# A change to a kernel

A Trainium2 kernel in raw Bass. Each change is traced through the code before it is run; then its result is given, and at the end why.

## The inputs

From the reference program:

~~~python
D_MODEL = 1024
BATCH = 1
SEQ = 256
DEPTH = 2
HEAD_DIM = 64
HEADS_PER_GROUP = 8
DILATION_GROUPS = ((128, 1), (512, 4), (2048, 16))
N_GROUPS = len(DILATION_GROUPS)
N_ATTN_HEADS = N_GROUPS * HEADS_PER_GROUP
QKV_WIDTH = N_ATTN_HEADS * HEAD_DIM
ATTN_OUT = HEADS_PER_GROUP * HEAD_DIM
CONV_WIDTH = D_MODEL
CONV_K = 3
D_FF = ((8 * D_MODEL // 3) + 127) // 128 * 128
IN_WIDTH = 3 * QKV_WIDTH + 3 * CONV_WIDTH + 2 * D_MODEL
NUM_BUCKETS = 32
MAX_DISTANCE = 2048
BLOCK = 128
N_SUB = 3
EPS = 1e-6
NEG_INF = -1e30
DEPTH_2 = 1
CHUNK = 64
N_HEADS = 16
N_KV_HEADS = 4
WINDOW = 128
WINDOW_CHUNKS = WINDOW // CHUNK
N_BUCKETS = 32
MAX_DISTANCE_2 = 128
LRU_WIDTH = D_MODEL
LRU_BLOCKS = 16
LRU_BLOCK = LRU_WIDTH // LRU_BLOCKS
CONV_WIDTH_2 = 4
LRU_C = 8.0
D_FF_2 = 2816
RMS_EPS = 1e-6
Q_W = N_HEADS * HEAD_DIM
KV_W = N_KV_HEADS * HEAD_DIM
IN_W = Q_W + 2 * KV_W + 2 * LRU_WIDTH
N_BRANCHES = 2
NEG_INF_2 = -1e30
_drawn_inputs = setup_inputs
def setup_inputs(seed=0):
    out = dict(first_inputs(seed))
    for name, value in second_inputs(seed + 1).items():
        if name != "x":
            out[name + "_2"] = value
    return out
def setup_inputs(seed=0):
    import zlib
    import numpy as np
    out = dict(_drawn_inputs(seed))
    spreads = {}
    factors = {'rg_a_b_2': 4.374, 'attn_sinks_2': 8.0, 'ffn2_post_g_2': 3.552}
    for name, (base, spread) in spreads.items():
        noise = np.random.default_rng([zlib.crc32(name.encode()), seed]).standard_normal(out[name].shape)
        drawn = base * np.exp(spread * noise) if base else spread * noise
        out[name] = __import__('jax').numpy.asarray(drawn.astype(out[name].dtype))
    for name, factor in factors.items():
        out[name] = (out[name] * factor).astype(out[name].dtype)
    return out
~~~

## The kernel

This version passes the check below. Parts that the changes do not touch are left out, as marked.

~~~python
import math
from contextlib import ExitStack
import concourse.bass as bass
from concourse import mybir
F32 = mybir.dt.float32
F32R = mybir.dt.float32r
ALU = mybir.AluOpType
ACT = mybir.ActivationFunctionType
AX = mybir.AxisListType.X
P = 128
T = 256
D = 1024
# ... lines 13 to 22 left out
STAGES = ("ffn", "mix1", "ffn", "ffn", "mix1", "ffn", "ffn", "mix2", "ffn")
UNITS = {"ffn": 3 * NG, "mix1": 48, "mix2": 34}
# ... lines 25 to 44 left out
def is_up(s, k):
    return STAGES[s] == "ffn" and k not in [down_unit(i) for i in range(NG)]
def slot_tables():
    slot, prev, full, last = [], [], [], {}
    raws = [32, 32, 32]
    for s, kind in enumerate(STAGES):
        for k in range(UNITS[kind]):
            n = len(slot)
            if kind == "ffn" and k % 4 == 3 or kind != "ffn" and k == UNITS[kind] - 1:
# ... lines 54 to 63 left out
def ada_no(p, u):
    return u - 8 if p == 0 else 4 + (p - 1) * ADA_UNITS + u
def ffn_ada(s):
    if s == 0:
        units, twice = [(0, u) for u in range(8, 12)] + [(1, u) for u in range(12)], (1, 2, 3, 4, 5, 6)
    elif s in (2, 3):
# ... lines 70 to 78 left out
def stat_events():
# ... lines 80 to 85 left out
    return {e: i for i, e in enumerate(ev)}
# ... lines 87 to 92 left out
def build(nc, a, out):
    ctx = ExitStack()
    with ctx:
        def sb(name, shape, dt=F32, where=None):
            return (where or ctx).enter_context(nc.sbuf_tensor(name, shape, dt))
        def sem(name):
            return ctx.enter_context(nc.semaphore(name))
# ... lines 100 to 107 left out
        acc = sb("acc", [P, 3 * D])
# ... lines 109 to 118 left out
        ones = sb("ones", [P, 1])
# ... lines 120 to 129 left out
        nsink = sb("nsink", [P, 16])
# ... lines 131 to 136 left out
            S = sb("S", [P, 2, 768], F32, r)
# ... lines 138 to 147 left out
        with ExitStack() as r:
            oneh1 = sb("oneh1", [33, 3 * 384], F32, r)
            oneh2 = sb("oneh2", [32, 384], F32, r)
            relt1 = sb("relt1", [33, 24], F32, r)
            relt2 = sb("relt2", [32, 16], F32, r)
            lines = sb("lines", [16, 4, 384], F32, r)
# ... lines 154 to 178 left out
            ub_a = sb("ub_a", [P, KC, P], F32, r)
# ... lines 180 to 184 left out
        xc, gl, ra, ig, lt, lw = (acc[:, i * 512:(i + 1) * 512] for i in range(6))
# ... lines 186 to 198 left out
        PA = ctx.enter_context(nc.psum_tensor("PA", [P, 1024], F32))
        PB = ctx.enter_context(nc.psum_tensor("PB", [P, 1024], F32))
        PC = ctx.enter_context(nc.psum_tensor("PC", [P, 2048], F32))
        prod = [PA[:, 0:512], PA[:, 512:1024], PC[:, 1536:2048]]
        MOD = PB[:, 512:528]
        SC = PC[:, 0:1024]
        PT = PB[:, 0:768]
        OB = PC[:, 1024:1280]
        OT = PC[:, 1280:1536]
        RA = PB[:, 512:1024]
        RX = PC[:, 1536:2048]
        def pair(i):
            return PB if i % 2 else PA
# ... lines 212 to 216 left out
        ada_d, ada_p, ada_used = sem("ada_d"), sem("ada_p"), sem("ada_used")
# ... lines 218 to 222 left out
        xn_done, tn_done, ua_done, ud_done = sem("xn_done"), sem("tn_done"), sem("ua_done"), sem("ud_done")
        nh_done, nl_done = sem("nh_done"), sem("nl_done")
        mod_done, mods_rdy = sem("mod_done"), sem("mods_rdy")
# ... lines 226 to 234 left out
        in_full, rel_full, ones_rdy = sem("in_full"), sem("rel_full"), sem("ones_rdy")
        const_done, rowsT, vec_done, cs_done = sem("const_done"), sem("rowsT"), sem("vec_done"), sem("cs_done")
        lines_mm, lines_sb, lines_out = sem("lines_mm"), sem("lines_sb"), sem("lines_out")
        xc_done, rg_mm, gl_done = sem("xc_done"), sem("rg_mm"), sem("gl_done")
        lru_a, lru_v = sem("lru_a"), sem("lru_v")
        wrg_zero, wrg_full, sink_full = sem("wrg_zero"), sem("wrg_full"), sem("sink_full")
# ... lines 241 to 250 left out
        ffn2_v = [tuple([a[f"ffn{n}_w1_2"].rearrange("l (k p) f -> l p k f", p=P),
                         a[f"ffn{n}_w3_2"].rearrange("l (k p) f -> l p k f", p=P),
                         a[f"ffn{n}_w2_2"].rearrange("l (i f p) d -> l i p f d", p=P, f=2)])
# ... lines 254 to 262 left out
        def tail_banks(tail, wide):
            n, out_ = 0, []
            for kind, j in tail:
                if kind == "ya" and wide:
                    out_.append(PC[:, 0:1024])
# ... lines 268 to 290 left out
        def _(sp):
            def load(n, *srcs):
                if n >= 3:
                    sp.wait_ge(lo_done, n - 2)
                elif n == 1:
                    sp.wait_ge(ada_p, 3)
                else:
                    sp.wait_ge(ada_d, 3 + n // 2)
                dst = raw[:, n % 3, :].rearrange("p (k f) -> p k f", k=srcs[0].shape[1])
                w = srcs[0].shape[2]
                for g, src in enumerate(srcs):
                    sp.dma_start(dst[:, :, g * w:(g + 1) * w], src).then_inc(raw_full[n % 3], 16)
            def load_ada(unit):
                if unit is None:
                    return
                p, u = unit
                n = ada_no(p, u)
# ... lines 308 to 314 stand in the diff
            def ffn(s, g_v, u_v, d_v):
                b = BASE[s]
                mid, end = ffn_ada(s)
                def up(i, kh):
                    rows_, c = slice(4 * kh, 4 * kh + 4), slice(i * UC, (i + 1) * UC)
                    load(b + up_unit(i, kh), g_v[:, rows_, c], u_v[:, rows_, c])
                up(0, 0)
                up(0, 1)
                up(1, 0)
                up(1, 1)
                load(b + down_unit(0), d_v[0])
                for i in range(NG):
                    load_ada(mid[i])
                    if i + 2 < NG:
                        up(i + 2, 0)
                        up(i + 2, 1)
                    elif i + 2 == NG:
                        load(b + down_unit(NG - 1), d_v[NG - 1])
                    load_ada(end[i])
                    if i + 2 < NG:
                        load(b + down_unit(i + 1), d_v[i + 1])
            def tail(s, at, units, srcs, wo, ada):
                for n, (kind, j) in enumerate(units):
# ... lines 338 to 362 left out
            for u in range(8):
                c = u % 4
                if u >= 4:
                    if c % 2:
                        sp.wait_ge(ada_p, c // 2 + 1)
                    else:
                        sp.wait_ge(ada_d, c // 2 + 1)
                sp.dma_start(raw[:, c, :].rearrange("p (k f) -> p k f", k=KC),
                             ada_v[0][:, :, u * UC:(u + 1) * UC]).then_inc(raw_full[c], 16)
            for l in range(DEPTH):
                ffn(3 * l, wg_v[2 * l], wu_v[2 * l], wd_v[2 * l])
                mixer(3 * l + 1, l)
                ffn(3 * l + 2, wg_v[2 * l + 1], wu_v[2 * l + 1], wd_v[2 * l + 1])
            ffn(6, *[v[0] for v in ffn2_v[0]])
            for n, c in enumerate([5, 0, 1, 2, 3, 4, 6, 10, 7, 11, 8, 12, 9, 13]):
# ... lines 378 to 381 left out
            ffn(8, *[v[0] for v in ffn2_v[1]])
            for t in range(2):
                for h in range(2):
                    sp.wait_ge(x_done, x_ready(8, t, h))
                    sp.dma_start(out[t * P:(t + 1) * P, h * 512:(h + 1) * 512], x[:, t, h * 512:(h + 1) * 512])\
                        .then_inc(out_full, 16)
            sp.wait_ge(out_full, 64)
        @block.gpsimd
        def _(gp):
            gp.memset(ident[:, :], 0.0).then_inc(const_done, 1)
            gp.memset(ones[:, :], 1.0).then_inc(const_done, 1)
# ... lines 393 to 398 left out
            gp.memset(relt1[32:33, :], 1.0).then_inc(const_done, 1)
# ... lines 400 to 412 left out
            gp.wait_ge(lines_sb, 1)
            gp.dma_start(scr1.rearrange("(g h) n -> h g n", g=3), lines[0:8, 0:3, :]).then_inc(lines_out, 16)
            gp.dma_start(scr2[:, :], lines[0:16, 3, :]).then_inc(lines_out, 16)
            gp.dma_start(nsink[:, :], a["attn_sinks_2"].to_broadcast([P, 16])).then_inc(sink_full, 16)
            gp.wait_ge(lines_out, 32)
# ... lines 418 to 440 left out
            for g, name in enumerate(("rg_a_w_2", "rg_x_w_2")):
# ... lines 442 to 449 left out
        def _(act):
            A = nc.scalar.activation
            def split(n):
                act.wait_ge(raw_full[n % 3], RAW_FULL[n])
                if PREV[n] >= 0:
                    act.wait_ge(unit_done, PREV[n] + 1)
                A(parts_of(n)[0], raw[:, n % 3, :], ACT.Copy).then_inc(hi_done, 1)
# ... lines 457 to 474 left out
            def apply(Aq, t):
# ... lines 476 to 482 left out
                def evict(c):
                    return A(ub[:, c, :], PC[:, t * D + c * P:t * D + (c + 1) * P], ACT.Identity,
                             scale=gain[:, c:c + 1], bias=(z8 if shift is None else shift)[:, c:c + 1])
# ... lines 486 to 500 left out
            def change(s, between, behind):
                Aq = s + 1
                for t in range(2):
                    if s == 5:
                        row_std(("f", s, t), half_of(t), lambda h: act.wait_ge(x_done, x_ready(s, t, h)), 1.0)
                    if s >= 6:
                        row_std(("p", s, t), lambda h: PC[:, t * D + h * 512:t * D + (h + 1) * 512],
# ... lines 508 to 515 left out
            def ffn(s, fo):
                b = BASE[s]
                def silu(i, t):
                    if t:
                        after(b + up_unit(i, 1))
                    else:
                        act.wait_ge(gu0_done, fo * NG + i + 1)
                    A(sg[:, t, :], pair(i)[:, t * 512:t * 512 + UC], ACT.Silu).then_inc(sil_done, 1)
                def hidden(i):
                    act.wait_ge(hT_done, (fo * NG + i) * 2 + 2)
                    if i > 1:
                        after(b + down_unit(i - 2))
                    A(by_tile(hid(cH, i)), turned(i), ACT.Copy).then_inc(hH_done, 2)
                def hidden_tile(i, t):
                    act.wait_ge(hT_done, (fo * NG + i) * 2 + t + 1)
                    A(by_tile(hid(cH, i))[:, t], turned(i)[:, t], ACT.Copy).then_inc(hH_done, 1)
                split(b + 3)
                silu(0, 0)
                silu(0, 1)
                split(b + 4)
                for i in range(1, NG):
                    split(b + 3 * i + 2)
                    hidden(i - 1)
                    if i < NG - 1:
                        split(b + 3 * i + 3)
                        silu(i, 0)
                        silu(i, 1)
                        split(b + 3 * i + 4)
                if s < 8:
                    split(b + 33)
                silu(NG - 1, 0)
                silu(NG - 1, 1)
                A(spare[:, :], eps[:, 0:1], ACT.Sqrt)
                hidden_tile(NG - 1, 0)
                if s < 8:
                    split(b + 34)
                hidden_tile(NG - 1, 1)
# ... lines 553 to 576 left out
            def tail(s, at, units, banks, to_gate, gbias, mH, m32, n0, per_chunk):
                b = BASE[s] + at
                for n, (kind, j) in enumerate(units):
# ... lines 580 to 582 left out
                    if kind in ("ga", "gc"):
                        dst = to_gate(kind, j)
                        if gbias is None:
# ... lines 586 to 592 left out
                    elif kind == "yc":
# ... lines 594 to 611 left out
            for n, name in enumerate(("ffn1_pre_g_2", "ffn1_post_g_2", "mix_pre_g_2", "mix_post_g_2",
# ... lines 613 to 616 left out
            for n, name in enumerate(("conv_b_2", "rg_a_b_2", "rg_x_b_2", "lru_lambda_2")):
# ... lines 618 to 620 left out
            act.dma_start(oneh1[:, :], a["onehot_1"]).then_inc(rel_full, 16)
            act.dma_start(oneh2[:, :], a["onehot_2"]).then_inc(rel_full, 16)
            act.dma_start(relt1[0:32, :], a["rel_bias"]).then_inc(rel_full, 16)
            act.dma_start(relt2[:, :], a["rel_bias_2"]).then_inc(rel_full, 16)
            act.wait_ge(vec_done, 1)
            A(cs[:, :], vec[:, V_C:V_C + KC], ACT.Silu).then_inc(cs_done, 1)
            A(lamk[:, 0, :], vec[:, V_LAM:V_LAM + KC], ACT.Abs).then_inc(lam_a, 1)
            act.wait_ge(lam_a, 1)
            A(lamk[:, 1, :], lamk[:, 0, :], ACT.Exp, scale=-1.0).then_inc(lam_a, 1)
            act.wait_ge(lam_a, 2)
            A(lamk[:, 2, :], lamk[:, 1, :], ACT.Ln, bias=1.0).then_inc(lam_a, 1)
            A(lamk[:, 3, :], vec[:, V_LAM:V_LAM + KC], ACT.Relu, scale=-1.0).then_inc(lam_a, 1)
            act.wait_ge(const_done, 6)
# ... lines 634 to 641 stand in the diff
            def mixer(s, l):
                b = BASE[s]
                for n in range(6):
                    after(b + n)
                    if n % 2:
                        for t in range(2):
                            i = A(v1[:, t, n // 2 * 512:(n // 2 + 1) * 512], pair(1 - n // 2 % 2)[:, t * 512:(t + 1) * 512],
                                  ACT.Copy)
                        i.then_inc(v_done, 1)
                    split(b + n + 3)
                for n in range(12):
# ... lines 653 to 696 left out
            for l in range(DEPTH):
                s = 3 * l
                ffn(s, 2 * l)
# ... lines 700 to 702 left out
                ffn(s + 2, 2 * l + 1)
                change(s + 2, nothing, mixer_behind(s + 3))
            ffn(6, 4)
            change(6, nothing, lambda: split(BASE[7] + 2))
            b = BASE[7]
            for n in range(6):
# ... lines 709 to 711 left out
                elif n:
# ... lines 713 to 715 left out
            def lru(j, stage):
# ... lines 717 to 720 left out
                elif stage == 1:
# ... lines 722 to 764 left out
            ffn(8, 5)
            change(8, nothing, nothing)
        @block.vector
        def _(dve):
            V = nc.vector
            def split(n):
                dve.wait_ge(hi_done, n + 1)
                h, l = parts_of(n)
                V.tensor_tensor(l, raw[:, n % 3, :], h.bitcast(F32), ALU.subtract).then_inc(lo_done, 1)
            def after(n):
                dve.wait_ge(unit_done, n + 1)
            def ada_unit(col, slot, full, done):
                dve.wait_ge(raw_full[slot], full)
                w = raw[:, slot, :].rearrange("p (k f) -> p k f", k=KC)
                o = acc[:, col:col + UC]
                V.tensor_scalar(o, w[:, 0, :], cs[:, 0:1], None, ALU.mult)
                for k in range(1, KC):
                    dve.drain()
                    i = V.scalar_tensor_tensor(o, w[:, k, :], cs[:, k:k + 1], o, ALU.mult, ALU.add)
                i.then_inc(done, 1)
            def ada(unit):
                if unit is not None:
                    ada_unit(unit[1] * UC, 3, (ada_no(*unit) + 3) * 16, ada_used)
            def mods(p):
                l, s = divmod(p, 3)
                dve.wait_ge(mod_done, p + 1)
                V.tensor_tensor(modt[:, :], MOD, vec[:, l * 128 + s * 24:l * 128 + s * 24 + 16], ALU.add)
                dve.drain()
                g = V_NORM + l * 24 + s * 8
                V.scalar_tensor_tensor(nsc[:, :], modt[:, 8:16], 1.0, vec[:, g:g + KC], ALU.add, ALU.mult)\
                    .then_inc(mods_rdy, 1)
                dve.drain()
            def gates_in(p):
                dve.wait_ge(gate_mm, p + 1)
                dve.wait_ge(gb_full, (p + 1) * 16)
                V.tensor_tensor(gate_b[:, 0:512], PB[:, 0:512], gate_b[:, 0:512], ALU.add)
                V.tensor_tensor(gate_b[:, 512:1024], PB[:, 512:1024], gate_b[:, 512:1024], ALU.add)\
                    .then_inc(gate_rdy, 1)
            def recip(e):
                E = STAT[e]
                dve.wait_ge(std_done, E + 1)
                V.reciprocal(rstd[:, E:E + 1], rowsq[:, E, 3:4])
                dve.drain()
                return rstd[:, E:E + 1]
            def normed(Aq, t):
                xn = norm_tiles(Aq)[0]
# ... lines 811 to 816 stand in the diff
            def apply(Aq, t):
                ub = norm_tiles(Aq)[1]
                gain, shift = gains(Aq)
                dve.wait_ge(tn_done, 4 * Aq + 2 * t + 2)
                for c in range(4, KC):
                    src = PC[:, t * D + c * P:t * D + (c + 1) * P]
                    if shift is None:
                        i = V.tensor_scalar(ub[:, c, :], src, gain[:, c:c + 1], None, ALU.mult)
                    else:
                        i = V.tensor_scalar(ub[:, c, :], src, gain[:, c:c + 1], shift[:, c:c + 1], ALU.mult, ALU.add)
                    if c % 2:
                        i.then_inc(ud_done, 1)
                dve.drain()
# ... lines 830 to 834 left out
            def add_gated(s, t):
                for h in range(2):
                    xh = x[:, t, h * 512:(h + 1) * 512]
                    d_ready(dve, s, t, h)
                    dve.drain()
                    V.tensor_tensor(f1[:, :], PC[:, t * D + h * 512:t * D + (h + 1) * 512],
                                    gate_b[:, h * 512:(h + 1) * 512], ALU.mult)
                    dve.drain()
                    V.scalar_tensor_tensor(xh, f1[:, :], 1.0 if STAGES[s] == "mix1" else 0.5, xh,
                                           ALU.mult, ALU.add).then_inc(x_done, 1)
            def final_norm(t):
# ... lines 846 to 848 left out
                for h in range(2):
                    xh = x[:, t, h * 512:(h + 1) * 512]
                    V.scalar_tensor_tensor(xh, xh, rs, final_b[:, h * 512:(h + 1) * 512], ALU.mult, ALU.mult)\
                        .then_inc(x_done, 1)
            def add_postnorm(s, t):
# ... lines 854 to 856 left out
                for h in range(2):
                    xh = x[:, t, h * 512:(h + 1) * 512]
                    d_ready(dve, s, t, h)
                    dve.drain()
                    V.scalar_tensor_tensor(f1[:, :], PC[:, t * D + h * 512:t * D + (h + 1) * 512], rs,
                                           gate_b[:, h * 512:(h + 1) * 512], ALU.mult, ALU.mult)
                    dve.drain()
                    V.tensor_tensor(xh, xh, f1[:, :], ALU.add).then_inc(x_done, 1)
            def change(s, early, between, behind):
                Aq = s + 1
                for t in range(2):
# ... lines 868 to 875 left out
                    if s < 8:
                        normed(Aq, t)
                        if t == 0:
                            between()
                            if Aq < 6:
                                mods(Aq)
# ... lines 882 to 884 left out
            def ffn(s, fo, first=None):
                b = BASE[s]
                mid, end = ffn_ada(s)
                def mult(i, t):
                    dve.wait_ge(sil_done, (fo * NG + i) * 2 + t + 1)
                    V.tensor_tensor(hs[:, t, :], pair(i)[:, t * 512 + UC:(t + 1) * 512], sg[:, t, :], ALU.mult)\
                        .then_inc(h32_done, 1)
                def low(i):
                    dve.wait_ge(hH_done, (fo * NG + i) * 2 + 2)
                    V.tensor_tensor(by_tile(hid(cL, i)), turned(i), by_tile(hid(cH, i)).bitcast(F32), ALU.subtract)\
                        .then_inc(hL_done, 2)
                def low_tile(i, t):
                    dve.wait_ge(hH_done, (fo * NG + i) * 2 + t + 1)
# ... lines 898 to 908 stand in the diff
                    low(i - 1)
                    split(b + 3 * i + 3)
                    ada(mid[i])
                    mult(i, 0)
                    mult(i, 1)
                    if i == 6 and s < 6:
                        gates_in(s)
                    split(b + 3 * i + 4)
                    ada(end[i])
                split(b + 32)
                low(NG - 2)
                if s < 8:
                    split(b + 33)
                mult(NG - 1, 0)
                mult(NG - 1, 1)
                low_tile(NG - 1, 0)
                return lambda: low_tile(NG - 1, 1)
            def tick(blk, st0, s0, k, buse, n=4):
                if k < n:
# ... lines 928 to 937 left out
                    if blk == 2 and s % 2 == 0:
                        V.memset(b[0:64, :, 0:64], NEG)
                        V.memset(b[64:128, :, 192:256], NEG)
                        dve.drain()
# ... lines 942 to 945 left out
                    dve.drain()
# ... lines 947 to 949 left out
                    else:
                        V.reduce_max(negm[:, s % 4, :], L, AX, negate=True)
                        dve.drain()
                        V.tensor_tensor(negm[:, s % 4, :], negm[:, s % 4, :], nsink[:, 2 * h:2 * h + 2], ALU.min)
                        dve.drain()
                        V.tensor_tensor(sgap[:, s % 4, :], negm[:, s % 4, :], nsink[:, 2 * h:2 * h + 2],
                                        ALU.subtract).then_inc(lg_done, 1)
                if 2 <= k:
# ... lines 958 to 961 left out
                    if blk == 1:
                        V.reciprocal(rinv[:, 0:1], ssum[:, s % 4, 0:1])
                        dve.drain()
                        h, t = s // 2, s % 2
                        V.tensor_scalar(otok[:, (h // 2) % 2, t, (h % 2) * HD:(h % 2 + 1) * HD],
                                        OB[:, (s % 2) * P:(s % 2) * P + HD], rinv[:, 0:1], None, ALU.mult)\
                            .then_inc(o_done, 1)
                    else:
                        V.tensor_tensor(ssum[:, s % 4, :], ssum[:, s % 4, :], esk[:, s % 4, :], ALU.add)
                        dve.drain()
                        V.reciprocal(rinv[:, :], ssum[:, s % 4, :])
                        dve.drain()
                        hp, t = s // 2, s % 2
                        for e in range(2):
                            i = V.tensor_scalar(otok[:, hp % 2, t, e * HD:(e + 1) * HD],
                                                OB[:, (s % 2) * P + e * HD:(s % 2) * P + (e + 1) * HD],
                                                rinv[:, e:e + 1], None, ALU.mult)
# ... lines 979 to 983 left out
            def tail(s, at, units, banks, to_gate, mH, mL, m32, ya, wide, n0, sg0, per_chunk, ada_):
                sgn = sg0
                b = BASE[s] + at
                for n, (kind, j) in enumerate(units):
                    if ada_ is not None and n <= 10 and n % 2 == 0:
# ... lines 989 to 994 left out
                    elif kind == "ya":
                        dve.wait_ge(sg_done, sgn)
                        if wide:
                            for e in range(2):
                                V.tensor_tensor(ya[:, e * 512:(e + 1) * 512], banks[n][:, e * 512:(e + 1) * 512],
                                                to_gate("ga", e)[:, :], ALU.mult)
                        else:
                            V.tensor_tensor(ya[:, :], banks[n], to_gate("ga", j)[:, :], ALU.mult)
                    else:
                        dve.wait_ge(sg_done, sgn)
                        V.tensor_tensor(m32[:, :], banks[n], to_gate("gc", j)[:, :], ALU.mult)
                        dve.drain()
                        e = (j % 2) if wide else 0
                        V.tensor_tensor(m32[:, :], m32[:, :], ya[:, e * 512:(e + 1) * 512], ALU.add)\
                            .then_inc(m32_done, 1)
                        dve.wait_ge(mH_done, n0 + j + 1)
                        V.tensor_tensor(mL[:, 2 * j:2 * j + 2, :].rearrange("p c t -> p (c t)"), m32[:, :],
                                        mH[:, 2 * j:2 * j + 2, :].rearrange("p c t -> p (c t)").bitcast(F32),
                                        ALU.subtract).then_inc(mL_done, 1)
                        dve.wait_ge(mL_done, n0 + j + 1)
                    split(b + n + 3)
                split(b + len(units) + 3)
# ... lines 1017 to 1044 stand in the diff
                V.tensor_tensor(lamk[:, 5, :], lamk[:, 1, :], lamk[:, 5, :], ALU.subtract)
                V.reciprocal(lamk[:, 0, :], lamk[:, 4, :])
                dve.drain()
                V.tensor_tensor(lamk[:, 5, :], lamk[:, 5, :], lamk[:, 0, :], ALU.mult)
                V.tensor_tensor(lamk[:, 2, :], lamk[:, 2, :], lamk[:, 3, :], ALU.add)
                dve.drain()
                V.tensor_tensor(lamk[:, 2, :], lamk[:, 2, :], lamk[:, 5, :], ALU.add)
                dve.drain()
                V.tensor_scalar(lamk[:, 0, :], lamk[:, 2, :], -8.0, None, ALU.mult)
                dve.drain()
            def mixer(s, l):
                b = BASE[s]
# ... lines 1057 to 1066 left out
                def conv(j, taps):
                    for tap in taps:
                        if tap == 0:
                            for m in range(2):
                                V.tensor_scalar(f3[:, m * T:(m + 1) * T], cpad[:, m, 2:2 + T],
                                                cwl[:, 2 * j + m:2 * j + m + 1], None, ALU.mult)
                            continue
                        dve.drain()
                        for m in range(2):
                            V.scalar_tensor_tensor(f3[:, m * T:(m + 1) * T], cpad[:, m, 2 + tap:2 + tap + T],
                                                   cwl[:, tap * 8 + 2 * j + m:tap * 8 + 2 * j + m + 1],
                                                   f3[:, m * T:(m + 1) * T], ALU.mult, ALU.add)
                    if taps[-1] == 2:
                        dve.drain()
                        V.tensor_tensor(f3[:, :], f3[:, :], f1[:, :], ALU.mult).then_inc(c32_done, 1)
# ... lines 1082 to 1090 left out
                for j in range(4):
# ... lines 1092 to 1108 left out
                    V.tensor_tensor(cpad[:, :, 4:], prod[2].rearrange("p (c t) -> p c t", c=2),
                                    f2[:, :].rearrange("p (c t) -> p c t", c=2), ALU.mult)
# ... lines 1111 to 1117 left out
            def ffn_change(s, late, behind):
# ... lines 1119 to 1123 left out
                elif s < 8:
# ... lines 1125 to 1127 left out
                    change(s, early, nothing, behind)
                else:
                    change(s, late, nothing, nothing)
            def wo_change(s, behind):
                def between():
                    split(BASE[s + 1])
                    split(BASE[s + 1] + 1)
                change(s, nothing, between, behind)
            for l in range(DEPTH):
                s = 3 * l
                ffn_change(s, ffn(s, 2 * l, small_terms if l == 0 else None), lambda: split(BASE[s + 1] + 2))
# ... lines 1139 to 1144 stand in the diff
                if n == 0:
                    after(b)
                    V.tensor_copy(v2[:, :, :], prod[0].rearrange("p (t f) -> p t f", t=2))
                if n == 5:
                    dve.wait_ge(cv_act, 4 * 2 * 2 + 1)
                    V.tensor_copy(k2s[0:64, :, :], k2[64:128, :, :])
                    V.tensor_copy(k2s[64:128, :, :], k2[0:64, :, :])
                split(b + n + 3)
            def lru(j, stage):
                if stage == 0:
                    dve.wait_ge(lru_a, 3 * j + 1)
                    for m in range(2):
                        i = V.tensor_scalar(lw[:, m * T:(m + 1) * T], ra[:, m * T:(m + 1) * T],
                                            lamk[:, 0, 2 * j + m:2 * j + m + 1], None, ALU.mult)
                    i.then_inc(lru_v, 1)
                    V.tensor_tensor(ig, ig, xc, ALU.mult).then_inc(lru_v, 1)
                elif stage == 1:
                    dve.wait_ge(lru_a, 3 * j + 2)
                    V.tensor_tensor(lw, ra, ra, ALU.mult)
                    dve.drain()
                    V.scalar_tensor_tensor(lw, lw, 1.0, lt, ALU.add, ALU.mult).then_inc(lru_v, 1)
                else:
                    dve.wait_ge(lru_a, 3 * j + 3)
                    V.tensor_tensor(lt, lt, ig, ALU.mult).then_inc(lru_v, 1)
                    dve.drain()
                    for m in range(2):
                        V.tensor_tensor_scan(lw[:, m * T:(m + 1) * T], ra[:, m * T:(m + 1) * T],
                                             lt[:, m * T:(m + 1) * T], 0.0, ALU.mult, ALU.add)
                    dve.drain()
                    dve.wait_ge(gl_done, j + 1)
                    V.tensor_tensor(lw, lw, gl, ALU.mult).then_inc(lru_v, 1)
# ... lines 1176 to 1179 left out
            def conv2(j):
                V.tensor_copy(cpad[:, :, 4:], prod[0].rearrange("p (c t) -> p c t", c=2))
                dve.drain()
                for m in range(2):
                    c = 2 * j + m
                    V.tensor_scalar(xc[:, m * T:(m + 1) * T], cpad[:, m, 1:1 + T],
                                    vec[:, V_CONV2 + c:V_CONV2 + c + 1], vec[:, V_CONVB2 + c:V_CONVB2 + c + 1],
                                    ALU.mult, ALU.add)
                for tap in (1, 2, 3):
                    dve.drain()
                    for m in range(2):
                        c = V_CONV2 + 8 * tap + 2 * j + m
                        i = V.scalar_tensor_tensor(xc[:, m * T:(m + 1) * T], cpad[:, m, 1 + tap:1 + tap + T],
                                                   vec[:, c:c + 1], xc[:, m * T:(m + 1) * T], ALU.mult, ALU.add)
# ... lines 1194 to 1220 left out
            ffn_change(8, ffn(8, 5), nothing)
        @block.tensor
        def _(pe):
            MM = nc.tensor.matmul
            def arrive(n):
                pe.wait_ge(lo_done, n + 1)
            def mm3(o, n, c0, w, xh, xl, first, last):
                wh, wl = parts_of(n)
                MM(o, wh[:, c0:c0 + w], xl, start=first, stop=False, skip_group_check=True)
                MM(o, wl[:, c0:c0 + w], xh, start=False, stop=False, skip_group_check=True)
                return MM(o, wh[:, c0:c0 + w], xh, start=False, stop=last, skip_group_check=True)
            def tok3(o, n, c0, w, xh, xl, first, last):
                wh, wl = parts_of(n)
                MM(o, xl, wh[:, c0:c0 + w], start=first, stop=False, skip_group_check=True)
                MM(o, xh, wl[:, c0:c0 + w], start=False, stop=False, skip_group_check=True)
                return MM(o, xh, wh[:, c0:c0 + w], start=False, stop=last, skip_group_check=True)
# ... lines 1237 to 1249 left out
                i.then_inc(unit_done, 1)
            def wide(n, o, kh, t, first, last, Aq=None, mid=None):
                arrive(n)
                for e in range(2):
                    for kk in (0, 1) if e == 0 else (2, 3):
                        k = 4 * kh + kk
                        if Aq is not None:
                            need(Aq, t, k)
                        i = tok3(o, n, kk * 512, 512, tile_of(nh, k, t), tile_of(nl, k, t),
                                 first and kk == 0, last and kk == 3)
                    if e == 0 and mid is not None:
# ... lines 1261 to 1273 stand in the diff
                pe.wait_ge(ones_rdy, (p + 1) // 3 + 1)
                for h in range(2):
                    i = MM(PB[:, h * 512:(h + 1) * 512], ones_w[:, :], acc[:, 2 * D + h * 512:2 * D + (h + 1) * 512],
                           start=True, stop=True)
                i.then_inc(gate_mm, 1)
            def turn_x(Aq, t):
                xn = norm_tiles(Aq)[0]
                for h in range(2):
                    pe.wait_ge(xn_done, 4 * Aq + 2 * t + h + 1)
                    for c in range(4 * h, 4 * h + 4):
# ... lines 1284 to 1290 stand in the diff
                    m = wide(n, pair(i)[:, t * 512:(t + 1) * 512], kh, t, kh == 0, kh == 1, Aq, mid)
                    if t:
                        m.then_inc(unit_done, 1)
                    elif kh:
                        m.then_inc(gu0_done, 1)
                def turn_h(i, t):
                    pe.wait_ge(h32_done, (fo * NG + i) * 2 + t + 1)
                    for f in range(2):
                        m = nc.tensor.transpose(turned(i)[:, t, f], hs[:, t, f * P:(f + 1) * P], ident[:, :])
                    m.then_inc(hT_done, 1)
                def down(i, t, h):
                    n = b + down_unit(i)
                    arrive(n)
                    pe.wait_ge(hL_done, (fo * NG + i) * 2 + (t + 1 if i == NG - 1 else 2))
                    for f in range(2):
                        m = tok3(PC[:, t * D + h * 512:t * D + (h + 1) * 512], n, f * D + h * 512, 512,
                                 tile_of(hid(cH, i), f, t), tile_of(hid(cL, i), f, t), i == 0 and f == 0, i == NG - 1 and f == 1)
                    if (t, h) == (1, 1):
                        m.then_inc(unit_done, 1)
                    elif i == NG - 1:
                        m.then_inc(d_done, 1)
                up(0, 0, 0, s)
# ... lines 1313 to 1318 stand in the diff
                    up(i, 0, 0)
                    up(i, 0, 1)
                    turn_h(i - 1, 0)
                    turn_h(i - 1, 1)
                    up(i, 1, 0)
                    up(i, 1, 1)
                    if i < NG - 1:
# ... lines 1326 to 1331 stand in the diff
                i = NG - 1
                down(i - 1, 0, 0)
                turn_h(i, 0)
                down(i - 1, 0, 1)
                down(i, 0, 0)
                down(i, 0, 1)
                turn_h(i, 1)
                down(i - 1, 1, 0)
                down(i - 1, 1, 1)
                if s < 5:
                    mods(s + 1)
                    turn_x(s + 1, 0)
                down(i, 1, 0)
                down(i, 1, 1)
                if 5 <= s < 8:
                    turn_x(s + 1, 0)
            def tick(blk, st0, s0, k, v, taken=None, n=4):
                if k < n:
# ... lines 1350 to 1353 left out
                    for g, (qt, qc, p0, kt, kc, _) in enumerate(parts(blk, s)):
                        c0 = g * w if blk == 1 else g * 512
                        i = MM(SC[:, c0:c0 + w], qt[p0:p0 + HD, qc, (s % 2) * P:(s % 2 + 1) * P],
# ... lines 1357 to 1366 left out
                if 2 <= k:
# ... lines 1368 to 1371 left out
                    if taken is not None:
# ... lines 1373 to 1375 left out
                    for g in range(len(ps)):
                        for kb in range(nb):
                            lone = blk == 2
                            c0 = (s % 2) * P + (g * HD if lone else 0)
                            i = MM(OB[:, c0:c0 + HD], pT[:, (g * nb + kb) * P:(g * nb + kb + 1) * P],
# ... lines 1381 to 1384 left out
            def chunk_T(n, ring, o_need):
                pe.wait_ge(o_done, o_need)
                if n is not None:
# ... lines 1388 to 1391 left out
            def tail(s, at, units, banks, oH, oL, wide_, first_unit, nka, taken):
                for n, (kind, j) in enumerate(units):
# ... lines 1394 to 1396 left out
                    elif kind in ("ga", "gc"):
                        unit(k, banks[n], nh, nl)
                    elif kind == "ya":
# ... lines 1400 to 1403 left out
            def out_proj(s, mH, mL, n0):
                b = BASE[s] + UNITS[STAGES[s]] - 4
                def part(j, t):
                    arrive(b + j)
                    pe.wait_ge(mL_done, n0 + j + 1)
                    for h in range(2):
                        for kk in range(2):
                            m = tok3(PC[:, t * D + h * 512:t * D + (h + 1) * 512], b + j, kk * D + h * 512, 512,
# ... lines 1412 to 1422 left out
                if s < 5:
                    mods(s + 1)
                turn_x(s + 1, 0)
                part(3, 1)
            pe.wait_ge(const_done, 8)
            pe.wait_ge(in_full, 18 * 16)
            for r in range(3):
                i = nc.tensor.transpose(PA[:, r * P:(r + 1) * P], rows[:, r, :], ident[:, :])
            i.then_inc(rowsT, 1)
            pe.wait_ge(cs_done, 1)
            def ada_cols_of(u):
                c = u % 4
                w = raw[:, c, :].rearrange("p (k f) -> p k f", k=KC)
                pe.wait_ge(raw_full[c], (u // 4 + 1) * 16)
                for f in range(2):
                    for k in range(KC):
# ... lines 1439 to 1455 stand in the diff
                    m = wide(b + n, pair(1 - n // 2 % 2)[:, t * 512:(t + 1) * 512], n % 2, t, n % 2 == 0, n % 2 == 1,
                             Aq, mid)
                    if t:
                        m.then_inc(unit_done, 1)
                value(0, 0, s)
                value(1, 0, s, lambda: turn_x(s, 1))
                value(0, 1, s)
                value(1, 1, s)
                for n in range(2, 6):
                    if n == 4:
                        pe.wait_ge(v_done, l * 3 + 1)
# ... lines 1467 to 1481 left out
                    for u in range(3):
                        arrive(c + u)
                        half(c + u, prod[u], 0, nh, nl)
                        if u == 0 and j:
                            chunk_T(l * 4 + j - 1 if j > 1 else None, (j - 1) % 2, st0 + 4 * j)
                        tick(1, st0, 4 * j, 2 * u, v1, l * 4 + j if j else None)
                        half(c + u, prod[u], 1, nh, nl).then_inc(unit_done, 1)
                        tick(1, st0, 4 * j, 2 * u + 1, v1)
                def first_unit(k, o):
                    unit(k, o, nh, nl)
                    chunk_T(l * 4 + 3, 1, st0 + 16)
# ... lines 1493 to 1499 stand in the diff
            b = BASE[7]
            def values2(t, Aq):
                arrive(b)
                for k in range(KC):
                    need(Aq, t, k)
                    m = tok3(prod[0][:, t * UC:(t + 1) * UC], b, k * UC, UC, tile_of(nh, k, t), tile_of(nl, k, t),
                             k == 0, k == KC - 1)
                return m
            values2(0, 7)
            turn_x(7, 1)
            values2(1, 7).then_inc(unit_done, 1)
# ... lines 1511 to 1523 left out
            for t in range(STEPS):
# ... lines 1525 to 1533 left out
                if i == 3:
# ... lines 1535 to 1537 left out
                    for m in range(2):
                        MM(RA[:, m * T:(m + 1) * T], wrg[:, 0, 2 * j + m, :], xc[:, m * T:(m + 1) * T],
                           start=True, stop=True, skip_group_check=True)
                        g = MM(RX[:, m * T:(m + 1) * T], wrg[:, 1, 2 * j + m, :], xc[:, m * T:(m + 1) * T],
# ... lines 1542 to 1550 left out
            ffn(8, 5)
def _bias_tables(np):
# ... lines 1553 to 1558 left out
    for g, (window, dil) in enumerate(((128, 1), (512, 4), (2048, 16))):
# ... lines 1560 to 1585 left out
~~~

## The check

Each version is built for the chip and then run in the instruction-level simulator with its race detector on. The run must end, and the outputs must be finite and agree with the reference within bounds. A version can fail by a data race, a semaphore race, a deadlock, NaN or inf, wrong values, a read of memory that it has not written, or a refusal by the build. The simulator fills memory that was never written with NaN and refuses most reads of bytes that still belong to an earlier tile.

## Change 1, to the kernel above

~~~diff
--- before.py
+++ after.py
@@ -308,7 +308,7 @@
                 if n:
                     sp.wait_ge(ada_used, n)
                 else:
-                    sp.wait_ge(ada_p, 4)
+                    sp.wait_ge(ada_d, 5)
                 sp.dma_start(raw[:, 3, :].rearrange("p (k f) -> p k f", k=KC),
                              ada_v[p // 3][:, :, (p % 3) * 3 * D + u * UC:(p % 3) * 3 * D + (u + 1) * UC])\
                     .then_inc(raw_full[3], 16)
@@ -634,8 +634,8 @@
             for t in range(2):
                 norm_x(0, t, lambda h: act.wait_ge(x_in, 16))
             split(0)
+            split(1)
             apply(0, 0)
-            split(1)
             apply(0, 1)
             A(spare[:, :], eps[:, 0:1], ACT.Silu)
             split(2)
@@ -811,6 +811,8 @@
                 rs = recip(("n", Aq, t))
                 if t:
                     dve.wait_ge(tn_done, 4 * Aq + 2)
+                elif Aq == 1:
+                    dve.wait_ge(lines_out, 32)
                 for h in range(2):
                     V.tensor_scalar(xn[:, h * 512:(h + 1) * 512], x[:, t, h * 512:(h + 1) * 512], rs, None, ALU.mult)\
                         .then_inc(xn_done, 1)
@@ -898,11 +900,11 @@
                     V.tensor_tensor(by_tile(hid(cL, i))[:, t], turned(i)[:, t], by_tile(hid(cH, i))[:, t].bitcast(F32),
                                     ALU.subtract).then_inc(hL_done, 1)
                 split(b + 3)
-                if first is not None:
-                    first()
                 mult(0, 0)
                 mult(0, 1)
                 split(b + 4)
+                if first is not None:
+                    first()
                 ada(end[0])
                 for i in range(1, NG - 1):
                     split(b + 3 * i + 2)
@@ -1017,28 +1019,24 @@
             dve.wait_ge(rowsT, 1)
             V.tensor_copy(vec[:, :], PA[:, 0:384]).then_inc(vec_done, 1)
             dve.wait_ge(cs_done, 1)
-            for u in range(0, 8, 2):
+            for n, u in enumerate((0, 2, 4, 6, 7)):
+                if n == 3:
+                    normed(0, 0)
                 ada_unit(u * UC, u % 4, (u // 4 + 1) * 16, ada_d)
-                if u == 0:
-                    normed(0, 0)
-            dve.wait_ge(lines_mm, 1)
-            V.tensor_copy(lines[0:8, 0, :], PA[0:8, 512:896])
-            V.tensor_copy(lines[0:8, 1, :], PB[0:8, 0:384])
-            V.tensor_copy(lines[0:8, 2, :], PC[0:8, 1536:1920])
-            V.tensor_copy(lines[0:16, 3, :], PA[0:16, 0:384])
-            dve.drain().then_inc(lines_sb, 1)
+            split(0)
             mods(0)
             apply(0, 0)
-            split(0)
+            split(1)
             normed(0, 1)
-            split(1)
             apply(0, 1)
             split(2)
             def small_terms():
+                dve.wait_ge(lines_mm, 1)
+                for g in range(4):
+                    V.tensor_copy(lines[0:(16 if g == 3 else 8), g, :], PC[0:(16 if g == 3 else 8), g * 512:g * 512 + 384])
+                dve.drain().then_inc(lines_sb, 1)
                 dve.wait_ge(lam_a, 4)
-                dve.wait_ge(sink_full, 16)
                 V.tensor_scalar(lamk[:, 4, :], lamk[:, 1, :], 1.0, None, ALU.add)
-                V.tensor_scalar(nsink[:, :], nsink[:, :], -1.0, None, ALU.mult)
                 dve.drain()
                 V.tensor_scalar(lamk[:, 5, :], lamk[:, 4, :], -1.0, None, ALU.add)
                 dve.drain()
@@ -1139,6 +1137,8 @@
                 mixer(s + 1, l)
                 wo_change(s + 1, lambda: split(BASE[s + 2] + 2))
                 ffn_change(s + 2, ffn(s + 2, 2 * l + 1), lambda: split(BASE[s + 3] + 2))
+            dve.wait_ge(sink_full, 16)
+            V.tensor_scalar(nsink[:, :], nsink[:, :], -1.0, None, ALU.mult)
             ffn_change(6, ffn(6, 4), lambda: split(BASE[7] + 2))
             b = BASE[7]
             for n in range(6):
@@ -1261,13 +1261,9 @@
                         mid()
                 return i
             def mods(p):
-                if p == 0:
-                    pe.wait_ge(ada_d, 4)
-                else:
-                    pe.wait_ge(ada_used, ada_no(p, 7) + 1)
+                pe.wait_ge(ada_used, ada_no(p, 7) + 1)
                 for c in range(16):
-                    if p or c // 2 % 2 == 0:
-                        i = MM(MOD[:, c:c + 1], acc[:, c * P:(c + 1) * P], ones[:, 0:1], start=True, stop=True)
+                    i = MM(MOD[:, c:c + 1], acc[:, c * P:(c + 1) * P], ones[:, 0:1], start=True, stop=True)
                 i.then_inc(mod_done, 1)
             def gate_sums(p):
                 pe.wait_ge(ada_used, ada_no(p, 11) + 1)
@@ -1284,7 +1280,7 @@
                         i = nc.tensor.transpose(PC[:, t * D + c * P:t * D + (c + 1) * P], xn[:, c * P:(c + 1) * P],
                                                 ident[:, :])
                     i.then_inc(tn_done, 1)
-            def ffn(s, fo):
+            def ffn(s, fo, first=None):
                 b = BASE[s]
                 def up(i, kh, t, Aq=None, mid=None):
                     n = b + up_unit(i, kh)
@@ -1313,6 +1309,8 @@
                 up(0, 1, 0, s, lambda: turn_x(s, 1))
                 up(0, 0, 1, s)
                 up(0, 1, 1, s)
+                if first is not None:
+                    first()
                 for i in range(1, NG):
                     if i == 7 and s < 6:
                         pe.wait_ge(gate_rdy, s + 1)
@@ -1326,6 +1324,8 @@
                         if i == 6 and s < 6:
                             pe.wait_ge(hL_done, (fo * NG + i - 1) * 2 + 2)
                             gate_sums(s)
+                        if i == 1 and first is not None:
+                            pe.wait_ge(lines_sb, 1)
                         for t in range(2):
                             for h in range(2):
                                 down(i - 1, t, h)
@@ -1439,17 +1439,21 @@
                         i = MM(MOD[:, 2 * u + f:2 * u + f + 1], w[:, k, f * P:(f + 1) * P], cs[:, k:k + 1],
                                start=k == 0, stop=k == KC - 1, skip_group_check=True)
                 i.then_inc(ada_p, 1)
-            ada_cols_of(1)
-            ada_cols_of(3)
-            pe.wait_ge(rel_full, 4 * 16)
-            for g, o in enumerate((PA[0:8, 512:896], PB[0:8, 0:384], PC[0:8, 1536:1920])):
-                MM(o, relt1[:, g * 8:(g + 1) * 8], oneh1[:, g * 384:(g + 1) * 384], start=True, stop=True)
-            MM(PA[0:16, 0:384], relt2[:, :], oneh2[:, :], start=True, stop=True).then_inc(lines_mm, 1)
-            ada_cols_of(5)
-            ada_cols_of(7)
-            turn_x(0, 0)
-            mods(0)
-            pe.wait_ge(lines_sb, 1)
+            for n, u in enumerate((0, 2, 4, 6, 7)):
+                if n < 3:
+                    ada_cols_of(2 * n + 1)
+                if n == 3:
+                    turn_x(0, 0)
+                pe.wait_ge(ada_d, n + 1)
+                for c in (2 * u, 2 * u + 1):
+                    i = MM(MOD[:, c:c + 1], acc[:, c * P:(c + 1) * P], ones[:, 0:1], start=True, stop=True)
+            i.then_inc(mod_done, 1)
+            def bias_lines():
+                pe.wait_ge(rel_full, 4 * 16)
+                for g in range(3):
+                    MM(PC[0:8, g * 512:g * 512 + 384], relt1[:, g * 8:(g + 1) * 8], oneh1[:, g * 384:(g + 1) * 384],
+                       start=True, stop=True)
+                MM(PC[0:16, 1536:1920], relt2[:, :], oneh2[:, :], start=True, stop=True).then_inc(lines_mm, 1)
             def mixer(s, l):
                 b = BASE[s]
                 def value(n, t, Aq=None, mid=None):
@@ -1493,7 +1497,7 @@
                 tail(s, TAIL_AT1, TAIL1, BANK1, oH1, oL1, True, first_unit, 4, l * 4 + 4)
                 out_proj(s, mH1, mL1, l * 4)
             for l in range(DEPTH):
-                ffn(3 * l, 2 * l)
+                ffn(3 * l, 2 * l, None if l else bias_lines)
                 mixer(3 * l + 1, l)
                 ffn(3 * l + 2, 2 * l + 1)
             ffn(6, 4)
~~~

### Trace

1. Hunks in order.
   - SP `load_ada` with n = 0: the guard for `raw[:, 3, :]` goes from `ada_p` 4 to `ada_d` 5.
   - ACT: `split(1)` moves ahead of `apply(0, 0)`.
   - DVE `normed`: for Aq = 1, t = 0 it gains `dve.wait_ge(lines_out, 32)`.
   - DVE `ffn`: `first()` moves after `mult(0, 1)` and `split(b + 4)`.
   - DVE startup: unit 7 joins `ada_unit`, the `lines` copies go to `small_terms` and now read PC, and `split(0)`/`split(1)` move.
   - `nsink` negation moves to just before `ffn_change(6, ...)`.
   - PE `mods`: the p = 0 branch goes.
   - PE `ffn`: `first` hook, plus `lines_sb` wait before `down(0)`.
   - PE startup: column sums are interleaved, and `bias_lines` writes four PC banks.

2. Do the sixteen MOD columns all get a value? PE's `ada_cols_of` runs for 1, 3, 5 and gives columns 2,3, 6,7, 10,11. The ones-matmuls for u = 0, 2, 4, 6, 7 give 0,1, 4,5, 8,9, 12,13, 14,15. That is all 16. For u = 7, DVE writes acc columns 1792:2048, and PE reads `acc[:, 14*128:16*128]`, the same bytes, after `ada_d` 5. A start=True clears the bank's bits but not its data, and each k-group is finished before the next begins, so finished columns keep their values.

3. Raw slots. SP loads u = 4 after `ada_d` 1, 5 after `ada_p` 1, 6 after `ada_d` 2, and 7 after `ada_p` 2. Load 0 reuses slot 0 after `ada_d` 3 (u = 4 is the third DVE unit). Load 1 reuses slot 1 after `ada_p` 3 (u = 5 is the third PE unit). Load 2 reuses slot 2 after `ada_d` 4 (u = 6). The first later ada load reuses slot 3 after `ada_d` 5 (u = 7). With the old `ada_p` 4 there would have been a hang, since PE now counts only to 3; the new guard removes that. DVE's u = 7 waits `raw_full[3]` for 32, and the next one waits (0 + 3)*16 = 48. Both counts match.

4. Can the startup cycle? DVE does 0, 2, 4 and then `normed(0, 0)`, which needs `std_done` from ACT's earlier `norm_x`. PE does cols 1, waits `ada_d` 1, cols 3, waits 2, cols 5, waits 3, then `turn_x(0, 0)` on `xn_done` 2, which DVE gives before u = 6. PE then waits `ada_d` 4 and 5 and raises `mod_done`. DVE's `split(0)` needs `hi_done` 1. ACT issues `split(0)` without waiting for DVE's mods, and its raw load needs only `ada_d` 3. ACT's early `split(1)` needs load 1, hence `ada_p` 3, again nothing from ACT's own apply. DVE `apply(0, 0)` may depend on ACT's apply in its left-out tail, but ACT reaches that without DVE's `split(1)`. No cycle appears.

5. SP loads 3 and 4 need `lo_done` 1 and 2, i.e. DVE `split(0)` and `split(1)`. ACT `split(3)` and `split(4)` follow `split(2)` as before. DVE now does `split(4)` before `first()`. Its `hi_done` 5 needs ACT's two silus and load 4, and silu (0,1) needs `unit_done` 2 from `up(0, 1, 1)`, which PE issues before `bias_lines`. So DVE reaches `wait_ge(lines_mm, 1)`, and PE's `bias_lines` asks only for `rel_full` 64, raised by ACT's four early DMAs. PE then reaches `wait_ge(lines_sb, 1)` before `down(0)`, and DVE's copies need nothing beyond it. The hidden product of i = 0 comes through `low(0)`, later on DVE.

6. Does `bias_lines` overwrite transposes still being read from PC? `turn_x(0, 0)` fills columns 0:1024 and `turn_x(0, 1)` 1024:2048. ACT evicts c 0..3 and DVE c 4..7. PE has before this run `up(0, 0, 1)` and `up(0, 1, 1)`, with `need(Aq, t, k)` for k = 0..7 at t = 1, and both for t = 0 earlier. Those matmuls read `nh`/`nl`, which derive from the evicted data, so each bank's last read is behind a PE wait.

7. Next, writers after it. Between `bias_lines` and `down(0)` PE writes `pair(1)` = PB and `turned(0)`. The line of `turned` is left out; PC is the full 2048-column down accumulator, so nothing printed puts it there. DVE's copies read the four PC banks, then a drain raises `lines_sb`, and PE's wait in the i == 1 branch precedes `down(i - 1, ...)`. The PSUM page of the Trainium skill demands ordering by bank × quadrant between engines; these two waits give it. The four outputs are 384 columns at 0, 512, 1024, 1536, one bank each. Later `down(0)` starts with start=True, so its bits are reset.

8. Shapes: g = 0..2 write PC[0:8] and read `relt1` (33 rows) against `oneh1`; g = 3 writes PC[0:16, 1536:1920]. The copy takes 16 rows for g == 3 and 8 otherwise, columns `g * 512:g * 512 + 384`. The DMA reads `lines[0:8, 0:3, :]` and `lines[0:16, 3, :]`. All of it is written first.

9. Old `pe.wait_ge(lines_sb, 1)` before the first ffn is gone. What did it protect? PA, PB and PC banks holding lines; PA and PB no longer hold any. The vec copy from PA precedes the drained `ada_unit` chain, whose `ada_d` PE waits on, so `up(0, ...)` into PA is ordered. DVE's MOD read precedes `apply`, on which `nh` depends, so PB is safe too.

10. SBUF lifetime: `oneh1`, `relt1`, `lines` belong to a closed ExitStack and share bytes with other tiles, and they now live into ffn 0. Does something of ffn 0 lie there? Most of the declarations are left out. In the old order `xn`, `ub`, `sg` and `hs` were written without any printed wait on `lines_out`, so the passing run speaks against overlap with `lines`. For `oneh1` that evidence is weaker, since DVE's old startup wait on `lines_mm` ordered it. The new `lines_out` 32 wait covers the Aq = 1 tile; two DMAs of 16 make 32. This place stays partly unseen.

11. GpSimd waits `lines_sb` later now. `ident`, `ones` and the relt memset come before that wait, while `gates_in(0)` at i = 6 comes well after `small_terms`. `sink_full` is raised after the lines DMAs, and DVE waits for it before negating `nsink`. Its printed readers are the block 2 ticks of stage 7, after a whole ffn of drains on the same engine, so the sign is flipped once, before use. `lamk` keeps `lam_a` 4 and its drains.

12. PE `mods(p)` is now called only with s + 1 ≥ 1, waiting `ada_used` at `ada_no(p, 7) + 1`; p = 0 is counted once by the inline `mod_done`. DVE's `mods(0)` waits 1, so counts stay aligned. Later ada units overwrite acc 0:2048 only after DVE passed `mod_done` 1.

13. Weighing: no printed line yields a fault. The riskiest new access is `bias_lines` into all PC banks in the middle of ffn 0, closed by the `need` waits before it and `pe.wait_ge(lines_sb, 1)` after it. What remains is the unseen overlay of the onehot tiles. The forecast is a pass.

Verdict before the run: it passes the check (chance of passing: 77 in 100).

### Result

The version passed the check. It also gave the right result on a Trainium2 chip.

## Why change 1 passed

A near version failed with a data race:

~~~text
RaceCondition: Single-core race (core 0)
WRITE(ub_a) without proper synchronization with prior op READ(lines) that updates lines_out to 16, but this WRITE only waited on lines_out >= 0. The prior op is SDMA packets on SWDGE queue 0 (qPoolDynamic) engines 0,1,2,3,4,5,6,7 (#1 on engine 0).
Prior Instruction I-1006 :  PL DMACopy wait:S[lines_sb]>=1 out=[dt.float32@bias_lines_1_set:[[384, 8], [3072, 3], [1, 384]]] in=[dt.float32@lines_set:[[1536, 8], [384, 3], [1, 384]]] queue=qPoolDynamic mode=Copy oob_is_err=True cce_op=AluOpType.bypass single_packet=False ant_dge_precooked=False  update:S[lines_out]+=16
[cut]
~~~

From that version to this one:

~~~diff
--- before.py
+++ after.py
@@ -812,4 +812,6 @@
                 if t:
                     dve.wait_ge(tn_done, 4 * Aq + 2)
+                elif Aq == 1:
+                    dve.wait_ge(lines_out, 32)
                 for h in range(2):
                     V.tensor_scalar(xn[:, h * 512:(h + 1) * 512], x[:, t, h * 512:(h + 1) * 512], rs, None, ALU.mult)\
~~~

The easiest place to break was SBUF shared by `lines` and `ub_a`. Gpsimd's DMA reads `lines` after `lines_sb`, which this change moves into ffn 0, so the read may still run when the next norm writes `ub_a`. The message names that pair: WRITE(ub_a) against the DMACopy's READ(lines), "only waited on lines_out >= 0".

The two versions differ only in `elif Aq == 1: dve.wait_ge(lines_out, 32)`. Two DMAs of 16 make 32. DVE raises `xn_done` after it, PE's `turn_x` waits for `xn_done`, and the PSUM evictions into the `ub` tile follow `tn_done`. The writing instruction and the body of `norm_tiles` are not printed; it is likely an eviction of Aq = 1.

The kernel before the change was likely protected by `dve.wait_ge(sink_full, 16)` in `small_terms`. The sink DMA is issued after both `lines` DMAs on the gpsimd queue. The Trainium skill's DMA page says all 16 engines post on that path, and that within one queue of one engine a later descriptor's completion guarantees earlier ones have finished reading. The change moves that wait to before stage 6.

The deciding rule, from the message and that page: a compute engine's first write to bytes that a DMA issued by another engine reads, as in a tile that reuses them, needs a wait implying that the DMA has finished reading.

The trace in hindsight. Step 10 came nearest: it notes that "The new `lines_out` 32 wait covers the Aq = 1 tile". Its reasoning is false at "the passing run speaks against overlap with `lines`": the message shows `ub_a` and `lines` in conflict. The old order had a wait that implied the reads were over, `sink_full` 16. Step 11 saw that wait move but tied it only to `nsink`. Step 13 then ranks `bias_lines` in PC as riskiest, although the near version broke at `ub_a`. Steps 4, 7 and 10 lean on left-out lines: the tail of `apply`, `turned` and the tile declarations. The pass settles the doubt about the onehot tiles for the simulator; the chip run gave the right result.

To carry over. When a change delays a DMA's read of a scratch tile or moves a wait on a later DMA of the same queue, list the tiles that reuse those bytes and find a wait that implies the read has finished before their first write.
